# A change to a kernel

A Trainium2 kernel in raw Bass. Each change is traced through the code before it is run; then its result is given, and at the end why.

## The inputs

From the reference program:

~~~python
D_MODEL = 1024
BATCH = 1
SEQ = 512
DEPTH = 2
N_A_LAYERS = DEPTH // 2
N_B_LAYERS = DEPTH - N_A_LAYERS
CONV_WIDTH = 31
N_HEADS = 16
HEAD_DIM = D_MODEL // N_HEADS
D_FF = 4 * D_MODEL
D_PLE = 256
Q_BLOCK = 128
EPS = 1e-6
NEG_BIG = -1e30
DEPTH_2 = 1
LRU_WIDTH = 512
LRU_HEADS = 8
LRU_HEAD_DIM = LRU_WIDTH // LRU_HEADS
LRU_CONV = 4
LRU_C = 8.0
MOBA_HEADS = 8
MOBA_HEAD_DIM = 64
MOBA_WIDTH = MOBA_HEADS * MOBA_HEAD_DIM
MOBA_BLOCK = 256
MOBA_TOPK = 3
MOBA_Q_CHUNK = 16
MEM_LEN = 256
XATTN_HEADS = 4
XATTN_HEAD_DIM = 128
XATTN_WIDTH = XATTN_HEADS * XATTN_HEAD_DIM
N_BRANCH = 3
IN_COLS = 2 * LRU_WIDTH + 3 * MOBA_WIDTH + XATTN_WIDTH + N_BRANCH * D_MODEL
D_FF_2 = 3 * D_MODEL
FFN_CONV = 3
NORM_EPS = 1e-6
_drawn_inputs = setup_inputs
def setup_inputs(seed=0):
    out = dict(first_inputs(seed))
    for name, value in second_inputs(seed + 1).items():
        if name != "x":
            out[name + "_2"] = value
    return out
def setup_inputs(seed=0):
    import zlib
    import numpy as np
    out = dict(_drawn_inputs(seed))
    spreads = {}
    factors = {'mix_norm': 2.74,
     'conv_b_pw1': 5.219,
     'conv_b_dw': 2.767,
     'conv_ln_b': 5.596,
     'kv_norm': 4.45,
     'ple_norm': 8.0,
     'mix_norm_gain_2': 3.655,
     'lru_b_a_2': 29.157,
     'lru_b_x_2': 8.0,
     'mem_norm_gain_2': 8.0,
     'ffn_norm_gain_2': 10.471,
     'ffn_conv_b_2': 29.439,
     'final_norm_gain_2': 22.872,
     'lru_conv_b_2': 3.156}
    for name, (base, spread) in spreads.items():
        noise = np.random.default_rng([zlib.crc32(name.encode()), seed]).standard_normal(out[name].shape)
        drawn = base * np.exp(spread * noise) if base else spread * noise
        out[name] = __import__('jax').numpy.asarray(drawn.astype(out[name].dtype))
    for name, factor in factors.items():
        out[name] = (out[name] * factor).astype(out[name].dtype)
    return out
~~~

## The kernel

This version passes the check below. Parts that the changes do not touch are left out, as marked.

~~~python
from contextlib import ExitStack
import concourse.bass as bass
from concourse import mybir
F32 = mybir.dt.float32
F32R = mybir.dt.float32r
BF16 = mybir.dt.bfloat16
ALU = mybir.AluOpType
ACT = mybir.ActivationFunctionType
AX = mybir.AxisListType
P = 128
S = 512
D = 1024
KB = D // P
QB = S // P
SLAB = 16 * P
PART = SLAB // 2
RING = 4
AHEAD = RING - 1
# ... lines 19 to 23 left out
HALF = 512
# ... lines 25 to 40 left out
class Pos:
    def __init__(self, const, step=0, i=0):
        self.const, self.step, self.i = const, step, i
    def at(self, d=0):
        return self.const + d + self.step * self.i
    def slot(self, ring, d=0):
        return (self.const + d) % ring
    def turns(self, ring, d=0):
        assert self.step % ring == 0
        return (self.const + d) // ring + (self.step // ring) * self.i
    def plus(self, d):
        return Pos(self.const + d, self.step, self.i)
# ... lines 53 to 57 left out
    def at(self, b, t):
        return self.base + self.steps.index((b, t)) + 1
# ... lines 60 to 66 left out
def build(nc, hbm, out):
    led = Ledger()
    rows_of, freed_at, slab_at = [], [], []
    def phase(slabs=0, blks=0, rows=8, src=0, tiles=4, **more):
        at = {"slab": led.take("slab", slabs), "blk": led.take("blk", blks)}
        of = rows if isinstance(rows, list) else [rows] * slabs
        slab_at.extend(src + s // 2 for s in range(0, slabs))
        b = at["blk"]
        for s, r in enumerate(of):
            b += 8 // r if r else tiles * (1 - s % 2)
            freed_at.append(b)
        rows_of.extend(of)
        at.update({k: led.take(k, n) for k, n in more.items()})
        return at
# ... lines 81 to 89 left out
    ln = phase(split=8, norm=1)
    pw2 = phase(slabs=8, src=12, blks=8, split=8, sq=8, acc=7, norm=1, stat=1)
    ffn, gate = [None, None], [None, None]
    def plan_ffn(l):
        src = (16, 69)[l]
        ffn[l] = phase(slabs=64, blks=64, src=src, full=32, split=40, sq=8, acc=7, norm=1, stat=1)
        gate[l] = phase(slabs=8, src=src + 33, blks=8, sg=8, gm=8, hg=8, split=8 if l == 0 else 0, sq=8, acc=7, norm=1, stat=1)
    plan_ffn(0)
    kvsplit = phase(split=8)
    gq = phase(slabs=8, blks=8, src=53)
    gk = phase(slabs=8, blks=8, src=57)
    gv = phase(slabs=8, blks=16, rows=0, src=61)
    fox = phase(split=8, step=64, weighted=64, pt=64, pv=32)
    wo = phase(slabs=8, src=65, blks=8, split=8, sq=8, acc=7, norm=1, stat=1)
    plan_ffn(1)
    fin = phase(split=8, norm=1, stat=1)
    gqx = phase(slabs=4, blks=4, src=106)
# ... lines 107 to 114 stand in the diff
    gvm = phase(slabs=4, blks=8, rows=0, src=122)
    br[0] = phase(slabs=12, blks=16, rows=branch_rows, src=124, sg=8, gm=8)
    mob = phase(split=4, step=32, weighted=32, pt=32, pv=16)
    br[1] = phase(slabs=12, blks=16, rows=branch_rows, src=130, sg=8, gm=8)
    mrg = phase(split=8)
    wout = phase(slabs=8, src=136, blks=8, split=8, sq=8, acc=7, norm=1, stat=1)
    ffn2 = phase(slabs=72, src=140, blks=72, full=24, split=24, sq=8, acc=7, norm=1, stat=1)
    NS = led.count["slab"]
    assert sorted(slab_at[::2]) == list(range(NS // 2))
    with ExitStack() as ctx:
        def sb(name, shape, dt=F32, where=ctx):
            return where.enter_context(nc.sbuf_tensor(name, shape, dt))
        def sem(name):
            return ctx.enter_context(nc.semaphore(name))
        with ExitStack() as early:
            b_hi = sb("b_hi", [P, KB, S], F32R, early)
            b_lo = sb("b_lo", [P, KB, S], F32R, early)
        kT, rest_of_b = sb("kT", [P, KB, S]), sb("rest_of_b", [P, KB, S])
        a_hi, a_lo = sb("a_hi", [P, KB, S], F32R), sb("a_lo", [P, KB, S], F32R)
        A, B = (a_hi, a_lo), (b_hi, b_lo)
# ... lines 135 to 140 left out
        T = sb("T", [P, 4, S])
        U = sb("U", [P, 2, S])
        acc_sq, sqb = sb("acc_sq", [P, S]), sb("sqb", [P, 2, S])
        rstd, var = sb("rstd", [P, S]), sb("var", [P, S])
# ... lines 145 to 149 left out
        sp = sb("sp", [P, 8, 4])
# ... lines 151 to 166 left out
        with ExitStack() as lc:
            merged = sb("merged", [P, KB, S], F32, lc)
            with ExitStack() as c1:
                qx = sb("qx", [P, 4, S], F32, c1)
            with ExitStack() as c2:
                xap = sb("xap", [P, 4, S + 3], F32, c2)
                ga = sb("ga", [P, 4, S], F32, c2)
                xc = sb("xc", [P, 4, S], F32, c2)
                wga, wgx = sb("wga", [P, 4, P], F32, c2), sb("wgx", [P, 4, P], F32, c2)
            with ExitStack() as c3:
                qm, vm = sb("qm", [P, 4, S], F32, c3), sb("vm", [P, QB, HALF], F32, c3)
# ... lines 178 to 181 left out
        km = mkv[:, :].rearrange("p (c s) -> p c s", c=4)
# ... lines 183 to 200 left out
        gp = ctx.enter_context(nc.psum_tensor("gp", [P, 4, S], F32))
        ms = ctx.enter_context(nc.psum_tensor("ms", [P, 4, S], F32))
# ... lines 203 to 205 left out
        w_hi_done, w_lo_done = sem("w_hi_done"), sem("w_lo_done")
        blk_done = sem("blk_done")
        evac = [sem(f"evacuated{i}") for i in range(4)]
        hi_done, lo_done = sem("hi_done"), sem("lo_done")
        x_ready = [sem(f"x_ready{i}") for i in range(4)]
        par_ready, mem_ready = sem("par_ready"), sem("mem_ready")
        p_ready, wf_ready, wg_ready = sem("p_ready"), sem("wf_ready"), sem("wg_ready")
        const_ready, wf_zero, wg_zero, pad_zero = sem("const_ready"), sem("wf_zero"), sem("wg_zero"), sem("pad_zero")
        sq_done, acc_done, stat_done, var_done, rstd_done = (
# ... lines 215 to 225 left out
        sg_done = sem("sigmoid_done")
# ... lines 227 to 229 left out
        gm_done, hg_done = sem("gated"), sem("h_gated")
        h_done = sem("h_done")
# ... lines 232 to 239 left out
        xa_c, l_gate, l_act, l_chain, l_y = (
            sem("xa_conv"), sem("lru_gate_mm"), sem("lru_act"), sem("lru_chain"), sem("lru_y"))
# ... lines 242 to 246 left out
        def col(name, k, n=1):
            return par[:, COL[name] + k:COL[name] + k + n]
# ... lines 249 to 262 left out
        def _(q):
            def slab(pos, first):
                s = pos.slot(2)
                if not first:
                    q.wait_ge(w_lo_done, Pos(2 * pos.const, 2 * pos.step, pos.i).at(-2))
# ... lines 268 to 271 left out
            def slabs(a, b):
                while a < 2:
                    slab(Pos(a), True)
                    a += 1
                while b > a:
                    n = 1
                    while a + n < b and slab_at[2 * (a + n)] == slab_at[2 * a] + n:
                        n += 1
                    if n % 2 or n < 4:
                        slab(Pos(a), False)
                        a += 1
                        continue
                    with q.Fori(0, n // 2) as i:
                        slab(Pos(a, 2, i), False)
                        slab(Pos(a + 1, 2, i), False)
                    a += n
# ... lines 288 to 303 left out
            q.wait_ge(hg_done, gate[0]["hg"] + 8)
# ... lines 305 to 307 left out
            q.dma_start(negc_hbm, T[0:16, 3]).then_inc(f_stored, 16)
# ... lines 309 to 312 left out
                for hh in range(2):
                    r = 2 * j + hh
                    q.dma_start(fbias[:, r % 4], negc_hbm[r:r + 1, :].broadcast_to([P, S])).then_inc(bias_ready[r % 4], 16)
            fox_bias(0)
            fox_bias(1)
            slabs(gv["slab"] // 2 + 2, wo["slab"] // 2 + 3)
            for j in range(2, 8):
                fox_bias(j)
# ... lines 321 to 333 stand in the diff
                q.dma_start(o_v[:, 2 * c:2 * c + 2], h[:, 2 * c:2 * c + 2]).then_inc(stored, 16)
            q.wait_ge(stored, 64)
        @block.gpsimd
        def _(g):
            g.memset(ident[:], 0.0).then_inc(const_ready, 1)
            g.memset(identb[:], 0.0).then_inc(const_ready, 1)
            g.memset(tri[:], 0.0).then_inc(const_ready, 1)
            g.memset(inv_d[:], 1.0 / D).then_inc(const_ready, 1)
# ... lines 342 to 348 left out
            def slab(pos):
                src, at = part(pos)
                g.wait_ge(w_hi_done, pos.at(1))
                g.tensor_tensor(at(w_lo), src, f32(at(w_hi)), ALU.subtract).then_inc(w_lo_done, 1)
            def slabs(a, b):
                while a < b:
                    n = 1
                    while a + RING * n <= b and rows_of[a:a + RING] * n == rows_of[a:a + RING * n]:
                        n += 1
                    n -= 1
                    if n > 1:
                        with g.Fori(0, n) as i:
                            for s in range(RING):
                                slab(Pos(a + s, RING, i))
                        a += RING * n
                    else:
                        slab(Pos(a))
                        a += 1
            def add_taps(i, after):
                for n, (s, t) in enumerate(pool_w[i].steps):
# ... lines 369 to 371 left out
                    g.tensor_tensor(pool_sum[:, s], pool_sum[:, s], sqb[:, s], ALU.add).then_inc(pool_conv, 1)
# ... lines 373 to 382 left out
            slab(Pos(17))
            p_low(1)
            add_taps(2, {2: [18], 4: [19], 6: [20], 9: [21], 11: [22]})
            slab(Pos(23))
            g.wait_ge(m_hi, 1)
            g.tensor_tensor(M[1], mem_raw[:], f32(M[0]), ALU.subtract).then_inc(m_lo, 1)
            add_taps(3, {3: [24], 5: [25], 7: [26], 9: [27], 12: [28], 13: [29]})
            slabs(pw2["slab"] + 2, gq["slab"] + AHEAD)
# ... lines 391 to 402 stand in the diff
            g.tensor_copy(dist[:], dist[:].bitcast(dt_i)).then_inc(dist_ready, 1)
            last = gvm["blk"] + 7
            g.wait_ge(evac[3], last // 4 + 1)
            def mob_bias(j):
                if j >= 2:
                    g.wait_ge(biased, mob["step"] + 8 * (j - 1))
                for hh in range(2):
                    r = 2 * j + hh
                    g.tensor_tensor(mbias[:, r % 4], dist[:], col("slope", r).broadcast_to([P, S]), ALU.mult).then_inc(mb_ready, 1)
# ... lines 412 to 419 left out
            g.wait_ge(lo_done, mrg["split"] + 8)
            g.memset(gpad[:, :, 0:2], 0.0).then_inc(pad_zero, 1)
            slabs(ffn2["slab"], NS)
        def wait_blk(eng, pos, c):
            eng.wait_ge(blk_done, pos.at(c + 1))
        def wait_evac(eng, pos, c):
            eng.wait_ge(evac[pos.slot(4, c)], pos.turns(4, c) + 1)
        @block.tensor
        def _(pe):
            def free_bank(pos, c):
                b = pos.slot(4, c)
                if pos.const + c >= 4:
                    pe.wait_ge(evac[b], pos.turns(4, c))
                return b
# ... lines 434 to 437 left out
            def slab_ws(sp_, bp, x, k0=0, kk=8, n=S, ready=None, hook=None):
                s = sp_.slot(RING)
                cc = 8 // kk
                pe.wait_ge(w_lo_done, sp_.at(1))
                for c in range(cc):
                    b = free_bank(bp, c)
                    for k in range(kk):
                        if ready is not None and c == 0:
                            pe.wait_ge(lo_done, ready.at(k + 1))
                        at = (k * cc + c) * P
                        m = three(gp[:, b, 0:n], w_hi[:, s, at:at + P], w_lo[:, s, at:at + P],
                                  x[0][:, k0 + k, 0:n], x[1][:, k0 + k, 0:n], k == 0, k == kk - 1)
                    m.then_inc(blk_done, 1)
                    if hook and c == 0:
                        hook()
            def slab_xs(sp_, bp, x, tiles):
                pe.wait_ge(w_lo_done, sp_.at(2))
# ... lines 455 to 462 left out
            def gemm(at, x, n_slabs=8, hook=None, ready=None):
                a = 0
                if hook or ready is not None:
                    for a in range(RING):
                        slab_ws(Pos(at["slab"] + a), Pos(at["blk"] + a), x,
                                ready=Pos(ready) if a == 0 else None, hook=hook if a == 0 else None)
                    a = RING
                if n_slabs - a == RING:
                    for s in range(a, n_slabs):
                        slab_ws(Pos(at["slab"] + s), Pos(at["blk"] + s), x)
                elif n_slabs > a:
# ... lines 474 to 491 stand in the diff
            def col_stats():
                for t in range(QB):
                    m = pe.matmul(ms[:, 1, t:t + 1], acc_sq[:, t * P:t * P + P], inv_d[:, 0:1],
                                  start=True, stop=True, skip_group_check=True)
                m.then_inc(col_stat, 1)
            pe.wait_ge(const_ready, 7)
            def memory_stat():
                pe.wait_ge(msq_done, 1)
                pe.wait_ge(u_done, 1)
                for k in range(8):
                    m = pe.matmul(ms[:, 1, 0:MEM], inv_d[:], mem_sq[:, k], start=(k == 0), stop=(k == 7))
# ... lines 503 to 509 left out
            def pair(i, hook=None):
                for s in range(4):
                    slab_ws(Pos(pw1[i]["slab"] + s), Pos(pw1[i]["blk"] + s), A, ready=Pos(x0["split"]) if i == s == 0 else None,
                            hook=hook if s == 0 else None)
# ... lines 514 to 528 left out
            def mean(k):
                pe.wait_ge(conv_done, conv_end(k // 2, k % 2))
                return pe.matmul(ms[:, 1, :], inv_d[:], big[:, k], start=(k == 0), stop=(k == 7), skip_group_check=True)
            pe.wait_ge(mcol_done, 1)
            for k in range(6):
                mean(k)
            for s in range(2):
                slab_xs(Pos(memkv["slab"] + 4 + 2 * s), Pos(memkv["blk"] + 4 + 2 * s), M, 2)
            mean(6)
            mean(7).then_inc(mean_done, 1)
# ... lines 539 to 547 stand in the diff
                gemm(f, X, ready=src["split"], hook=lambda: stat(f, src["acc"] + 7))
                with pe.Fori(0, 3) as i:
                    for s in range(16):
                        down = s < 8
                        slab_ws(Pos(f["slab"] + 8 + s, 16, i), Pos(f["blk"] + 8 + s, 16, i),
                                H_ if down else X, ready=Pos(f["split"], 8, i) if s == 0 else None)
                for s in range(8):
                    slab_ws(Pos(f["slab"] + 56 + s), Pos(f["blk"] + 56 + s), H_, ready=Pos(f["split"] + 24) if s == 0 else None)
                gemm(gate[l], X, ready=f["split"] + 32, hook=lambda: stat(gate[l], f["acc"] + 7))
            ffn_layer(0, A, B)
# ... lines 558 to 564 stand in the diff
                m = three(ms[:, 2, :], wf_hi[:, k], wf_lo[:, k], a_hi[:, k], a_lo[:, k], k == 0, k == 7)
            m.then_inc(f_stat, 1)
            gemm(gk, A)
            with pe.Fori(0, 2) as i:
                for s in range(2):
                    slab_xs(Pos(gv["slab"] + 2 * s, 4, i), Pos(gv["blk"] + 4 * s, 8, i), A, 4)
            def attention(at, n, s_read, n_of, scores, v_of, vw, burst, lag):
                t0, per = at["step"], len(n_of)
# ... lines 573 to 592 left out
                def O_(pos, j):
                    pe.wait_ge(o_done, at["o"] + pos - t0 + per)
                    if j:
                        pe.wait_ge(lo_done, at["split"] + j)
# ... lines 597 to 620 left out
                pe.wait_ge(lo_done, at["split"] + n)
            def head_attention(at, n, queries, keys, values, before):
# ... lines 623 to 645 left out
                def V_(i):
                    j, qb = divmod(i, 4)
                    pe.wait_ge(pt_copied, at["pt"] + 2 * i + 2)
                    if qb == 0 and j >= 2:
                        pe.wait_ge(lo_done, at["split"] + j - 1)
# ... lines 651 to 665 left out
            gemm(wo, A, ready=fox["split"])
            ffn_layer(1, B, A)
            def c_stats():
                stat(gqx, gate[1]["acc"] + 7)
                pe.wait_ge(fin_acc, 7)
                pe.matmul(ms[:, 2, :], inv_d[:], acc_fin[:], start=True, stop=True).then_inc(stat_done, 1)
                for n, sums in enumerate((acc_sq[:], acc_fin[:])):
                    for t in range(QB):
# ... lines 674 to 685 stand in the diff
                    sl, bl = at["slab"] + 6 * half, at["blk"] + 8 * half
                    for s in range(4):
# ... lines 688 to 713 stand in the diff
            with pe.Fori(0, 2) as i:
                for s in range(24):
                    slab_ws(Pos(f["slab"] + 16 + s, 24, i), Pos(f["blk"] + 16 + s, 24, i),
                            A if s < 8 else B, ready=Pos(f["split"], 8, i) if s == 0 else None)
            for s in range(8):
                slab_ws(Pos(f["slab"] + 64 + s), Pos(f["blk"] + 64 + s), A, ready=Pos(f["split"] + 16) if s == 0 else None)
            stat(None, f["acc"] + 7)
        @block.scalar
        def _(act):
            def next_w(pos):
# ... lines 724 to 727 left out
                act.wait_ge(raw_ready[s // 2], 16 * (pos.turns(RING, AHEAD) + 1))
# ... lines 729 to 731 left out
                act.activation(at(w_hi), src, ACT.Copy).then_inc(w_hi_done, 1)
            def next_of(at, s):
                next_w(Pos(at["slab"] + s))
# ... lines 735 to 739 left out
            def prep(c, X, gain, at, ready):
                ready()
                square(c, at)
                act.activation(X[0][:, c], h[:, c], ACT.Copy, scale=col(gain, c)).then_inc(hi_done, 1)
            def finish_norm(at):
                act.wait_ge(var_done, at["norm"] + 1)
                act.activation(rstd[:], var[:], ACT.Sqrt).then_inc(rstd_done, 1)
            def finish_col(n):
                act.wait_ge(col_var, n + 1)
                act.activation(rcol[:], colv[:], ACT.Sqrt).then_inc(col_done, 1)
            act.wait_ge(raw_ready[0], 16)
            for s in range(2):
                src, at = part(Pos(s))
                act.activation(at(w_hi), src, ACT.Copy).then_inc(w_hi_done, 1)
            act.wait_ge(par_ready, 16)
            for c in range(8):
                act.wait_ge(x_ready[c // 2], 16)
                act.activation(A[0][:, c], h[:, c], ACT.Copy, scale=col("mix0", c)).then_inc(hi_done, 1)
# ... lines 758 to 761 left out
            act.activation(at(w_hi), src, ACT.Copy).then_inc(w_hi_done, 1)
# ... lines 763 to 767 left out
            def p_high(l):
# ... lines 769 to 771 left out
                act.activation(p_hi0[:], p_raw0[:], ACT.Copy).then_inc(p_hi_done, 1)
            def sigmoid(i, s):
                wait_evac(act, Pos(pw1[i]["blk"]), 2 * s + 1)
                act.activation(T[:, 2 * s + 1], T[:, 2 * s + 1], ACT.Sigmoid, bias=col("b_g1", 2 * i + s)).then_inc(sg_done, 1)
# ... lines 776 to 793 left out
            def projected(l, half):
# ... lines 795 to 797 left out
                for c in range(4 * half, 4 * half + 4):
                    wait_blk(act, bp, c)
                    act.activation(proj_sb[:, c], gp[:, bp.slot(4, c)], ACT.Copy).then_inc(evac[bp.slot(4, c)], 1)
# ... lines 801 to 905 left out
            for s in range(8):
# ... lines 907 to 912 left out
                if s == 4:
                    act.wait_ge(wf_ready, 16)
                    act.wait_ge(wf_zero, 2)
                    act.activation(wf_hi[:, :, 0:16], wf[:], ACT.Copy).then_inc(wf_hi_done, 1)
            for s in range(8):
                next_of(gk, s)
                if s == 0:
                    act.wait_ge(f_v, 2)
                    act.activation(T[0:16, 2], T[0:16, 1], ACT.Exp, scale=-1.0).then_inc(f_exp, 1)
# ... lines 922 to 924 left out
            def attention(at, X, k0, n, per, exp, pt_w, stats, lag):
# ... lines 926 to 931 left out
                def C_(pos, s):
# ... lines 933 to 935 left out
                    act.activation(probT[s % 4][:, 0:pt_w[s]], ms[:, 2 + s % 2, 0:pt_w[s]], ACT.Copy).then_inc(pt_copied, 1)
                def H_(j):
                    act.wait_ge(ot_done, at["unit"] + j + 1)
                    act.activation(X[0][:, k0 + j], gp[:, 2], ACT.Copy).then_inc(hi_done, 1)
# ... lines 940 to 952 left out
            def head_attention(at, X, k0, n):
# ... lines 954 to 960 left out
                def C_(s):
# ... lines 962 to 965 left out
                    act.activation(probT[s % 4][:, 0:w], ms[:, 2 + s % 2, 0:w], ACT.Copy).then_inc(pt_copied, 1)
                def H_(j):
                    act.wait_ge(pv_done, at["pv"] + 4 * (j + 1))
                    act.activation(X[0][:, k0 + j], gp[:, 2 + j % 2], ACT.Copy).then_inc(hi_done, 1)
# ... lines 970 to 981 left out
            act.activation(sp[:, 1], sp[:, 0], ACT.Exp, scale=-1.0).then_inc(sp_e, 1)
            ffn_layer(1, B, A)
            for s in range(4):
                next_of(gqx, s)
                if s == 0:
                    act.wait_ge(var_done, fin["norm"] + 1)
                    act.activation(rstd[:], T[:, 1], ACT.Sqrt).then_inc(rstd_done, 1)
                    finish_col(1)
                    act.activation(var[:], var[:], ACT.Sqrt).then_inc(rstd_done, 1)
            def x_exp(s):
                return act.activation(prob[:, s % 4, 0:MEM], ms[:, s % 2, 0:MEM], ACT.Exp,
                                      bias=nmax[:, s % 4:s % 4 + 1], accum_out=rsum[:, s % 4:s % 4 + 1])
            attention(xat, B, 4, 4, 4, x_exp, [MEM] * 4, 4, 3)
            def branch(n):
                at = br[n]
                for half in range(2):
                    bp = Pos(at["blk"] + 8 * half)
                    for s in range(6):
                        next_of(at, 6 * half + s)
# ... lines 1001 to 1007 stand in the diff
                wait_evac(act, Pos(gxg["blk"] + 4), j)
# ... lines 1009 to 1040 stand in the diff
            def gu(sp_, gl, fu, k):
                next_w(sp_)
                if not sp_.step and k == 0:
                    finish_norm(wout)
                next_w(sp_.plus(1))
                act.wait_ge(g_chain, gl.at(3 * (k + 1)))
                i = gl.i
                bias = col("cb", k) if not gl.step else par[:, bass.ds(COL["cb"] + 8 + k + 8 * i, 1)]
                act.activation(T[:, k % 2], T[:, k % 2], ACT.Gelu_apprx_tanh, bias=bias).then_inc(gelu_done, 1)
                act.wait_ge(full, fu.at(k + 1))
                act.activation(a_hi[:, k], U[:, k % 2], ACT.Copy).then_inc(hi_done, 1)
# ... lines 1052 to 1064 left out
        def _(v):
            def tt(o, a, b, op):
                return v.tensor_tensor(o, a, b, op)
            def stt(o, a, s, b, op0, op1):
                return v.scalar_tensor_tensor(o, a, s, b, op0, op1)
            def low(at, n, o, full_ap, hi):
                v.wait_ge(hi_done, at + n + 1)
                tt(o, full_ap, f32(hi), ALU.subtract).then_inc(lo_done, 1)
            def low_h(at, k, X, gain):
                v.wait_ge(hi_done, at["split"] + k + 1)
                stt(X[1][:, k], h[:, k], col(gain, k), f32(X[0][:, k]), ALU.mult, ALU.subtract).then_inc(lo_done, 1)
            def add_square(at, k):
# ... lines 1077 to 1081 left out
                tt(acc_sq[:], acc_sq[:], sqb[:, k % 2], ALU.add).then_inc(acc_done, 1)
            def prep(at, k, X, gain, soff=0):
                v.wait_ge(hi_done, at["split"] + soff + k + 1)
                stt(X[1][:, k], h[:, k], col(gain, k), f32(X[0][:, k]), ALU.mult, ALU.subtract).then_inc(lo_done, 1)
                add_square(at, k)
            def finish_var(at):
                v.wait_ge(eps_done, at["norm"] + 1)
                v.reciprocal(var[:], var[:]).then_inc(var_done, 1)
            def norm(at):
                v.wait_ge(stat_done, at["stat"] + 1)
                if at["norm"]:
                    v.wait_ge(rstd_done, at["norm"])
                v.tensor_scalar(var[:], ms[:, 0], EPS, None, ALU.add).then_inc(eps_done, 1)
                finish_var(at)
            def norm_col(n):
                v.wait_ge(col_stat, n + 1)
                v.tensor_scalar(colv[:], ms[:, 1, 0:QB], EPS, None, ALU.add).then_inc(col_eps, 1)
                v.wait_ge(col_eps, n + 1)
                v.reciprocal(colv[:], colv[:]).then_inc(col_var, 1)
            def scaled(o, bp, c):
                wait_blk(v, bp, c)
                b = bp.slot(4, c)
                tt(o, gp[:, b], rstd[:], ALU.mult).then_inc(evac[b], 1)
            v.wait_ge(par_ready, 16)
            tt(fin_gain[:], col("final1", 0, KB), col("mix2", 0, KB), ALU.mult).then_inc(fin_gain_done, 1)
            for s in range(2):
                src, at = part(Pos(s))
                v.wait_ge(w_hi_done, s + 1)
                tt(at(w_lo), src, f32(at(w_hi)), ALU.subtract).then_inc(w_lo_done, 1)
# ... lines 1111 to 1115 left out
            v.wait_ge(rstd_done, 1)
            v.wait_ge(pad_zero, 1)
            def out_a(i, s):
# ... lines 1119 to 1121 left out
                tt(ms[:, 1 + s], gp[:, b], rstd[:], ALU.mult).then_inc(evac[b], 1)
            def out_g(i, s):
                scaled(T[:, 2 * s + 1], Pos(pw1[i]["blk"]), 2 * s + 1)
            def make_u(i, s):
                bp, c = Pos(pw1[i]["blk"]), 2 * i + s
                v.wait_ge(sg_done, c + 1)
# ... lines 1128 to 1362 left out
            def head_attention(at, X, k0, n, bias_of, ready):
# ... lines 1364 to 1383 left out
                def L_(j):
                    v.wait_ge(hi_done, at["split"] + j + 1)
                    tt(X[1][:, k0 + j], gp[:, 2 + j % 2], f32(X[0][:, k0 + j]), ALU.subtract).then_inc(lo_done, 1)
# ... lines 1387 to 1417 left out
            v.wait_ge(stat_done, fin["stat"] + 1)
            v.wait_ge(rstd_done, gate[1]["norm"])
            v.tensor_scalar(var[:], ms[:, 0], EPS, None, ALU.add).then_inc(eps_done, 1)
            finish_var(gate[1])
            v.wait_ge(var_done, gate[1]["norm"] + 1)
            tt(T[:, 1], ms[:, 2], var[:], ALU.mult).then_inc(fin_chain, 1)
            v.wait_ge(fin_chain, 1)
            v.tensor_scalar(T[:, 1], T[:, 1], EPS, None, ALU.add).then_inc(eps_done, 1)
            v.wait_ge(eps_done, fin["norm"] + 1)
            v.reciprocal(T[:, 1], T[:, 1]).then_inc(fin_chain, 1)
            v.wait_ge(fin_chain, 2)
            tt(T[:, 1], T[:, 1], var[:], ALU.mult).then_inc(var_done, 1)
            v.wait_ge(col_stat, 2)
            v.tensor_scalar(colv[:], ms[:, 1, 0:QB], EPS, None, ALU.add).then_inc(col_eps, 1)
# ... lines 1432 to 1434 left out
            tt(colv2[:], ms[:, 1, QB:2 * QB], colv[:], ALU.mult).then_inc(fin_chain, 1)
            v.wait_ge(fin_chain, 4)
            v.tensor_scalar(colv2[:], colv2[:], EPS, None, ALU.add).then_inc(fin_chain, 1)
# ... lines 1438 to 1440 left out
            tt(colv[:], colv[:], colv2[:], ALU.mult).then_inc(col_var, 1)
            v.wait_ge(rstd_done, fin["norm"])
            for k in range(4):
                bp = Pos(gqx["blk"])
                wait_blk(v, bp, k)
                stt(qx[:, k], gp[:, bp.slot(4, k)], float(P) ** -0.5, rstd[:], ALU.mult, ALU.mult).then_inc(evac[bp.slot(4, k)], 1)
# ... lines 1447 to 1449 left out
            def branch(n, last=False):
                at = br[n]
                for half in range(2):
                    bp = Pos(at["blk"] + 8 * half)
                    if n != 2 and half:
                        v.wait_ge(gm_done, at["gm"] + 4)
                    for c in range(4):
                        scaled(T[:, c], bp, c)
                    for c in range(4):
                        v.wait_ge(sg_done, at["sg"] + 4 * half + c + 1)
                        wait_blk(v, bp, 4 + c)
                        b, m = bp.slot(4, 4 + c), merged[:, 4 * half + c]
                        if n == 2:
                            tt(m, gp[:, b], T[:, c], ALU.mult).then_inc(evac[b], 1)
                        else:
# ... lines 1465 to 1475 stand in the diff
            for j in range(4):
                scaled(ga[:, j], Pos(gxg["blk"] + 4), j)
                for t in range(4):
                    src = xap[:, j, t:t + S]
                    if t == 0:
                        wait_evac(v, Pos(gxg["blk"]), j)
                        m = v.tensor_scalar(xc[:, j], src, col("lru_w", j), col("lru_b", j), ALU.mult, ALU.add)
                    else:
                        v.wait_ge(xa_c, 4 * j + t)
                        m = stt(xc[:, j], src, col("lru_w", 4 * t + j), xc[:, j], ALU.mult, ALU.add)
                    m.then_inc(xa_c, 1)
            lch = [0]
            def link_l(ins):
# ... lines 1489 to 1528 stand in the diff
                if k < 8:
                    add_h(Pos(wout["blk"]), k)
                if k >= 1:
                    prep(wout, k - 1, B, "ffn2")
            f = ffn2
            norm(wout)
            v.wait_ge(rstd_done, wout["norm"] + 1)
            v.wait_ge(pad_zero, 3)
            def gu(bp, gl, ge, spl, k, w_of):
# ... lines 1538 to 1540 left out
                v.tensor_scalar(T[:, g], gpad[:, g, 0:S], w_of(k, 0), None, ALU.mult).then_inc(g_chain, 1)
                for t in range(1, 3):
                    v.wait_ge(g_chain, gl.at(3 * k + t))
                    stt(T[:, g], gpad[:, g, t:t + S], w_of(k, t), T[:, g], ALU.mult, ALU.add).then_inc(g_chain, 1)
# ... lines 1545 to 1547 left out
                tt(U[:, g], T[:, 2 + g], T[:, g], ALU.mult).then_inc(full, 1)
# ... lines 1549 to 1566 left out
            v.wait_ge(rstd_done, f["norm"] + 1)
            for k in range(8):
                stt(h[:, k], h[:, k], col("final2", k), rstd[:], ALU.mult, ALU.mult).then_inc(out_ready, 1)
# ... lines 1570 to 1573 left out
def _slabs(i):
# ... lines 1575 to 1602 left out
    def branch(n):
        for half in range(2):
            c = 6 * HALF + n * D + half * HALF
            plain(w, c, c + HALF)
            plain(i["w_branch_2"][0, n], half * HALF, (half + 1) * HALF, rows=4)
# ... lines 1608 to 1660 left out
~~~

## The check

Each version is built for the chip and then run in the instruction-level simulator with its race detector on. The run must end, and the outputs must be finite and agree with the reference within bounds. A version can fail by a data race, a semaphore race, a deadlock, NaN or inf, wrong values, a read of memory that it has not written, or a refusal by the build. The simulator fills memory that was never written with NaN and refuses most reads of bytes that still belong to an earlier tile.

## Change 1, to the kernel above

~~~diff
--- before.py
+++ after.py
@@ -107,8 +107,8 @@
     xat = phase(split=4, step=16, unit=4, pt=16, pv=16, o=16)
     br = [None] * 3
     branch_rows = [8, 8, 8, 8, 4, 4] * 2
+    gxg = phase(slabs=8, blks=8, src=114)
     br[2] = phase(slabs=12, blks=16, rows=branch_rows, src=108, sg=8)
-    gxg = phase(slabs=8, blks=8, src=114)
     lru = phase(split=4)
     gqm = phase(slabs=4, blks=4, src=118)
     gkm = phase(slabs=4, blks=4, src=120)
@@ -321,13 +321,13 @@
             q.wait_ge(lo_done, fox["split"] + 8)
             q.wait_ge(proj_stored[1], 16)
             q.dma_start(big1[:], proj_hbm[1]).then_inc(proj_back, 16)
-            slabs(wo["slab"] // 2 + 3, br[2]["slab"] // 2 + 3)
+            slabs(wo["slab"] // 2 + 3, gxg["slab"] // 2 + 3)
             for t, name in ((wga, "w_a"), (wgx, "w_x")):
                 q.wait_ge(wg_zero, 2)
                 for hh in range(2):
                     q.dma_start(t[64 * hh:64 * hh + 64, :, 64 * hh:64 * hh + 64],
                                 hbm[name][:, hh].rearrange("j i o -> i j o")).then_inc(wg_ready, 16)
-            slabs(br[2]["slab"] // 2 + 3, NS // 2)
+            slabs(gxg["slab"] // 2 + 3, NS // 2)
             o_v = out
             for c in range(4):
                 q.wait_ge(out_ready, 2 * (c + 1))
@@ -391,12 +391,12 @@
             g.wait_ge(hg_done, gate[0]["hg"] + 8)
             g.memset(f32(wf_hi[:]), 0.0).then_inc(wf_zero, 1)
             g.memset(f32(wf_lo[:]), 0.0).then_inc(wf_zero, 1)
-            slabs(gq["slab"] + AHEAD, br[2]["slab"] + AHEAD)
+            slabs(gq["slab"] + AHEAD, gxg["slab"] + AHEAD)
             g.wait_ge(lo_done, xat["split"] + 4)
             g.memset(wga[:], 0.0).then_inc(wg_zero, 1)
             g.memset(wgx[:], 0.0).then_inc(wg_zero, 1)
             g.memset(xap[:, :, 0:3], 0.0).then_inc(pad_zero, 1)
-            slabs(br[2]["slab"] + AHEAD, br[1]["slab"])
+            slabs(gxg["slab"] + AHEAD, br[1]["slab"])
             g.wait_ge(lo_done, lru["split"] + 4)
             g.iota(dist[:].bitcast(dt_i), pattern=[[1, S]], base=-3 * P, channel_multiplier=-1).then_inc(dist_ready, 1)
             g.wait_ge(dist_ready, 1)
@@ -474,18 +474,26 @@
                     with pe.Fori(0, (n_slabs - a) // RING) as i:
                         for s in range(a, a + RING):
                             slab_ws(Pos(at["slab"] + s, RING, i), Pos(at["blk"] + s, RING, i), x)
-            def first_two(at, x, ready):
+            def first_blocks(at, x, ready, n=2, hook=None, hook_k=8):
                 sp_, bp = Pos(at["slab"]), Pos(at["blk"])
-                pe.wait_ge(w_lo_done, sp_.at(2))
-                banks = [free_bank(bp, c) for c in range(2)]
+                banks = [free_bank(bp, c) for c in range(n)]
                 for k in range(8):
+                    if k == hook_k:
+                        hook()
                     pe.wait_ge(lo_done, ready + k + 1)
-                    for c in range(2):
+                    for c in range(n):
+                        if k == 0:
+                            pe.wait_ge(w_lo_done, sp_.at(c + 1))
                         s = sp_.slot(RING, c)
                         m = three(gp[:, banks[c], :], w_hi[:, s, k * P:k * P + P], w_lo[:, s, k * P:k * P + P],
                                   x[0][:, k], x[1][:, k], k == 0, k == 7)
                         if k == 7:
                             m.then_inc(blk_done, 1)
+                if hook and hook_k == 8:
+                    hook()
+            def rest_of(at, x, a, n):
+                for s in range(a, n):
+                    slab_ws(Pos(at["slab"] + s), Pos(at["blk"] + s), x)
             def stat(at, src_ready):
                 pe.wait_ge(acc_done, src_ready)
                 pe.matmul(ms[:, 0, :], inv_d[:], acc_sq[:], start=True, stop=True).then_inc(stat_done, 1)
@@ -539,9 +547,8 @@
             for k in range(8):
                 pe.wait_ge(csq_done, k + 1)
                 pe.matmul(ms[:, 2, :], inv_d[:], sqb[:, k % 2], start=(k == 0), stop=(k == 7)).then_inc(cvar_done, 1)
-            first_two(pw2, B, ln["split"])
-            for s in range(2, 8):
-                slab_ws(Pos(pw2["slab"] + s), Pos(pw2["blk"] + s), B)
+            first_blocks(pw2, B, ln["split"])
+            rest_of(pw2, B, 2, 8)
             def ffn_layer(l, X, H_):
                 f = ffn[l]
                 src = pw2 if l == 0 else wo
@@ -558,7 +565,8 @@
             def kv_stats():
                 stat(gq, gate[0]["acc"] + 7)
                 col_stats()
-            gemm(gq, B, ready=gate[0]["split"], hook=kv_stats)
+            first_blocks(gq, B, gate[0]["split"], hook=kv_stats)
+            rest_of(gq, B, 2, 8)
             pe.wait_ge(lo_done, kvsplit["split"] + 8)
             pe.wait_ge(wf_split, 1)
             for k in range(8):
@@ -674,12 +682,21 @@
                         m = pe.matmul(ms[:, 1, QB * n + t:QB * n + t + 1], sums[:, t * P:t * P + P], inv_d[:, 0:1],
                                       start=True, stop=True, skip_group_check=True)
                 m.then_inc(col_stat, 1)
-            gemm(gqx, A, n_slabs=4, ready=fin["split"], hook=c_stats)
+            first_blocks(gqx, A, fin["split"], n=3, hook=c_stats, hook_k=6)
+            rest_of(gqx, A, 3, 4)
             for c in range(4):
                 wait_evac(pe, Pos(gqx["blk"]), c)
             def x_scores(j, s):
                 pe.matmul(ms[:, s % 2, 0:MEM], qx[:, j, s * P:s * P + P], mk[:, j, :], start=True, stop=True).then_inc(scored, 1)
             attention(xat, 4, exped, [2] * 4, x_scores, lambda j, s, kb: mv[:, kb, j * P:j * P + P], P, 1, 3)
+            def lru_gates(j):
+                if j == 0:
+                    pe.wait_ge(wg_ready, 64)
+                pe.wait_ge(xa_c, 4 * (j + 1))
+                if j:
+                    pe.wait_ge(l_act, 4 * j - 2)
+                pe.matmul(ms[:, 0, :], wga[:, j], xc[:, j], start=True, stop=True).then_inc(l_gate, 1)
+                pe.matmul(ms[:, 1, :], wgx[:, j], xc[:, j], start=True, stop=True).then_inc(l_gate, 1)
             def branch(n, k0, ysplit, kn, late=4):
                 at = br[n]
                 for half in range(2):
@@ -688,26 +705,24 @@
                         if s == late and not half:
                             pe.wait_ge(lo_done, ysplit + kn)
                         slab_ws(Pos(sl + s), Pos(bl + s), A)
+                        if n == 2 and s == 1:
+                            lru_gates(2 * half)
                     pe.wait_ge(lo_done, ysplit + kn)
                     for s in range(2):
                         slab_ws(Pos(sl + 4 + s), Pos(bl + 4 + 2 * s), B, k0=k0, kk=4)
+                        if n == 2 and s == 0:
+                            lru_gates(2 * half + 1)
+            gemm(gxg, A)
             branch(2, 4, xat["split"], 4)
-            gemm(gxg, A)
-            pe.wait_ge(wg_ready, 64)
-            for j, (at, s) in enumerate(((gqm, 0), (gqm, 1), (gkm, 0), (gkm, 1))):
-                pe.wait_ge(xa_c, 4 * (j + 1))
-                if j:
-                    pe.wait_ge(l_act, 4 * j - 2)
-                pe.matmul(ms[:, 0, :], wga[:, j], xc[:, j], start=True, stop=True).then_inc(l_gate, 1)
-                pe.matmul(ms[:, 1, :], wgx[:, j], xc[:, j], start=True, stop=True).then_inc(l_gate, 1)
-                for c in range(2):
-                    slab_ws(Pos(at["slab"] + 2 * s + c), Pos(at["blk"] + 2 * s + c), A)
+            gemm(gqm, A, n_slabs=4)
+            gemm(gkm, A, n_slabs=4)
             for s in range(2):
                 slab_xs(Pos(gvm["slab"] + 2 * s), Pos(gvm["blk"] + 4 * s), A, 4)
             branch(0, 0, lru["split"], 4)
             head_attention(mob, 4, qm, km, vm, Pos(br[0]["blk"] + 12))
             branch(1, 4, mob["split"], 4, late=2)
-            gemm(wout, A, ready=mrg["split"])
+            first_blocks(wout, A, mrg["split"])
+            rest_of(wout, A, 2, 8)
             f = ffn2
             src = wout
             gemm(f, B, n_slabs=16, ready=src["split"], hook=lambda: stat(f, src["acc"] + 7))
@@ -1001,7 +1016,6 @@
                         if s < 4:
                             wait_evac(act, bp, s)
                             act.activation(T[:, s], T[:, s], ACT.Sigmoid).then_inc(sg_done, 1)
-            branch(2)
             for s in range(8):
                 next_of(gxg, s)
             for j in range(4):
@@ -1009,32 +1023,54 @@
                 act.activation(ga[:, j], ga[:, j], ACT.Gelu_apprx_tanh).then_inc(gelu_done, 1)
             def lru_hi(j):
                 act.wait_ge(l_y, j + 1)
-                act.activation(b_hi[:, j], U[:, 0], ACT.Copy).then_inc(hi_done, 1)
-            for j, (at, s) in enumerate(((gqm, 0), (gqm, 1), (gkm, 0), (gkm, 1))):
-                next_of(at, 2 * s)
+                act.activation(b_hi[:, j], ms[:, 3], ACT.Copy).then_inc(hi_done, 1)
+            def lru_act(j):
                 if j:
                     act.wait_ge(l_chain, 7 * j)
-                    lru_hi(j - 1)
                 for r, b in ((0, "lru_ba"), (1, "lru_bx")):
                     act.wait_ge(l_gate, 2 * j + r + 1)
-                    act.activation(T[:, r], ms[:, r], ACT.Sigmoid, bias=col(b, j)).then_inc(l_act, 1)
+                    act.activation(km[:, r], ms[:, r], ACT.Sigmoid, bias=col(b, j)).then_inc(l_act, 1)
                 act.wait_ge(l_act, 4 * j + 1)
                 if j == 0:
                     act.wait_ge(sp_chain, SP_OPS)
-                act.activation(T[:, 2], T[:, 0], ACT.Tanh, scale=sp[:, 7, j:j + 1]).then_inc(l_act, 1)
+                else:
+                    act.wait_ge(l_y, j)
+                act.activation(ms[:, 2], km[:, 0], ACT.Tanh, scale=sp[:, 7, j:j + 1]).then_inc(l_act, 1)
                 act.wait_ge(l_act, 4 * j + 3)
-                act.activation(T[:, 3], T[:, 2], ACT.Sqrt).then_inc(l_act, 1)
-                next_of(at, 2 * s + 1)
-            next_of(gvm, 0)
+                if j:
+                    act.wait_ge(lo_done, lru["split"] + j)
+                act.activation(ms[:, 3], ms[:, 2], ACT.Sqrt).then_inc(l_act, 1)
+            def gate_sigmoid(half, s):
+                wait_evac(act, Pos(br[2]["blk"] + 8 * half), s)
+                act.activation(T[:, s], T[:, s], ACT.Sigmoid).then_inc(sg_done, 1)
+            for half in range(2):
+                for s in range(2):
+                    next_of(br[2], 6 * half + s)
+                    if half and s == 0:
+                        lru_hi(1)
+                    gate_sigmoid(half, s)
+                next_of(br[2], 6 * half + 2)
+                lru_act(2 * half)
+                next_of(br[2], 6 * half + 3)
+                for s in range(2, 4):
+                    gate_sigmoid(half, s)
+                next_of(br[2], 6 * half + 4)
+                lru_hi(2 * half)
+                next_of(br[2], 6 * half + 5)
+                lru_act(2 * half + 1)
+            next_of(gqm, 0)
             lru_hi(3)
-            next_of(gvm, 1)
-            next_of(gvm, 2)
-            next_of(gvm, 3)
+            for s in range(1, 4):
+                next_of(gqm, s)
+            for at in (gkm, gvm):
+                for s in range(4):
+                    next_of(at, s)
             branch(0)
             head_attention(mob, B, 4, 4)
             branch(1)
             for k in range(8):
-                act.wait_ge(gm_done, br[1]["gm"] + 8)
+                if k >= 4:
+                    act.wait_ge(gm_done, br[1]["gm"] + k + 1)
                 act.activation(a_hi[:, k], merged[:, k], ACT.Copy).then_inc(hi_done, 1)
             add_and_prep(wout, B, "ffn2")
             f = ffn2
@@ -1465,11 +1501,8 @@
                             tt(T[:, c], gp[:, b], T[:, c], ALU.mult).then_inc(evac[b], 1)
                             wait_evac(v, bp, 4 + c)
                             tt(m, m, T[:, c], ALU.add).then_inc(gm_done, 1)
-            v.wait_ge(lo_done, fin["split"] + 8)
-            v.wait_ge(rstd_done, fin["norm"] + 1)
-            for n in range(KB):
-                stt(h[:, n], h[:, n], col("final1", n), var[:], ALU.mult, ALU.mult).then_inc(h_done, 1)
-            branch(2)
+                        if n == 1 and half:
+                            low(mrg["split"], c, a_lo[:, c], merged[:, c], a_hi[:, c])
             v.wait_ge(pad_zero, 2)
             for j in range(4):
                 scaled(xap[:, j, 3:], Pos(gxg["blk"]), j)
@@ -1489,40 +1522,68 @@
                 lch[0] += 1
                 ins.then_inc(l_chain, 1)
                 v.wait_ge(l_chain, lch[0])
-            for j in range(4):
+            def lru_root(j):
                 v.wait_ge(l_act, 4 * j + 3)
                 if j:
                     v.wait_ge(lo_done, lru["split"] + j)
-                link_l(v.tensor_scalar(U[:, 0], T[:, 2], 1.0, None, ALU.add))
+                link_l(v.tensor_scalar(U[:, 0], ms[:, 2], 1.0, None, ALU.add))
                 link_l(v.reciprocal(U[:, 0], U[:, 0]))
-                link_l(v.tensor_scalar(T[:, 0], U[:, 0], 2.0, -1.0, ALU.mult, ALU.add))
+                link_l(v.tensor_scalar(km[:, 2], U[:, 0], 2.0, -1.0, ALU.mult, ALU.add))
+            def lru_input(j):
                 v.wait_ge(l_act, 4 * j + 4)
-                link_l(tt(T[:, 3], T[:, 3], U[:, 0], ALU.mult))
-                link_l(stt(T[:, 3], T[:, 3], 2.0, T[:, 1], ALU.mult, ALU.mult))
-                link_l(tt(T[:, 3], T[:, 3], xc[:, j], ALU.mult))
-                link_l(v.tensor_tensor_scan(U[:, 1], T[:, 0], T[:, 3], 0.0, ALU.mult, ALU.add))
+                link_l(tt(ms[:, 3], ms[:, 3], U[:, 0], ALU.mult))
+                link_l(stt(ms[:, 3], ms[:, 3], 2.0, km[:, 1], ALU.mult, ALU.mult))
+                link_l(tt(ms[:, 3], ms[:, 3], xc[:, j], ALU.mult))
+            def lru_scan(j):
+                link_l(v.tensor_tensor_scan(ms[:, 2], km[:, 2], ms[:, 3], 0.0, ALU.mult, ALU.add))
                 v.wait_ge(gelu_done, j + 1)
-                tt(U[:, 0], U[:, 1], ga[:, j], ALU.mult).then_inc(l_y, 1)
-                if j == 0:
-                    v.wait_ge(xa_c, 16)
-                for k in range(2 * (j % 2), 2 * (j % 2) + 2):
-                    if j < 2:
-                        bp = Pos(gqm["blk"])
-                        wait_blk(v, bp, k)
-                        b = bp.slot(4, k)
-                        stt(qm[:, k], gp[:, b], 0.125, rstd[:], ALU.mult, ALU.mult).then_inc(evac[b], 1)
-                    else:
-                        scaled(km[:, k], Pos(gkm["blk"]), k)
-                low(lru["split"], j, b_lo[:, j], U[:, 0], b_hi[:, j])
-            v.wait_ge(lo_done, lru["split"] + 4)
+                tt(ms[:, 3], ms[:, 2], ga[:, j], ALU.mult).then_inc(l_y, 1)
+            def lru_low(j):
+                low(lru["split"], j, b_lo[:, j], ms[:, 3], b_hi[:, j])
+            def gate_in(half, c):
+                scaled(T[:, c], Pos(br[2]["blk"] + 8 * half), c)
+            def gate_out(half, c):
+                bp = Pos(br[2]["blk"] + 8 * half)
+                v.wait_ge(sg_done, br[2]["sg"] + 4 * half + c + 1)
+                wait_blk(v, bp, 4 + c)
+                b = bp.slot(4, 4 + c)
+                tt(merged[:, 4 * half + c], gp[:, b], T[:, c], ALU.mult).then_inc(evac[b], 1)
+            for half in range(2):
+                gate_in(half, 0)
+                gate_in(half, 1)
+                lru_root(2 * half)
+                gate_in(half, 2)
+                lru_input(2 * half)
+                gate_in(half, 3)
+                lru_scan(2 * half)
+                gate_out(half, 0)
+                lru_low(2 * half)
+                gate_out(half, 1)
+                lru_root(2 * half + 1)
+                gate_out(half, 2)
+                lru_input(2 * half + 1)
+                gate_out(half, 3)
+                lru_scan(2 * half + 1)
+                lru_low(2 * half + 1)
+            for k in range(4):
+                bp = Pos(gqm["blk"])
+                wait_blk(v, bp, k)
+                b = bp.slot(4, k)
+                stt(qm[:, k], gp[:, b], 0.125, rstd[:], ALU.mult, ALU.mult).then_inc(evac[b], 1)
+            for k in range(4):
+                scaled(km[:, k], Pos(gkm["blk"]), k)
             v.wait_ge(col_done, 2)
             v_blocks(gvm, vm, 2)
+            v.wait_ge(lo_done, fin["split"] + 8)
+            v.wait_ge(rstd_done, fin["norm"] + 1)
+            for n in range(KB):
+                stt(h[:, n], h[:, n], col("final1", n), var[:], ALU.mult, ALU.mult).then_inc(h_done, 1)
             branch(0)
             v.wait_ge(gm_done, br[0]["gm"] + 8)
             head_attention(mob, B, 4, 4, lambda r, qb, w: mbias[:, r % 4, 3 * P - qb * P:3 * P - qb * P + w],
                            lambda r: v.wait_ge(mb_ready, r + 1))
             branch(1)
-            for k in range(8):
+            for k in range(4, 8):
                 low(mrg["split"], k, a_lo[:, k], merged[:, k], a_hi[:, k])
             v.wait_ge(h_done, 8)
             for k in range(9):
~~~

### Trace

1. Hunks in order.
- Plan: `gxg` is taken before `br[2]`, so its slab and blk bases precede.
- sync and gpsimd: the range ends `br[2]["slab"]` become `gxg["slab"]`.
- PE: `first_two` becomes `first_blocks` (n, hook, hook_k) plus `rest_of`, used by pw2, gq, gqx and wout.
- PE: `lru_gates` (ms banks 0 and 1, `l_gate`) moves inside branch 2; gxg precedes it, and gqm and gkm become plain gemms.
- ACT: branch 2 and LRU are interleaved; scratch moves from T to `km[:, 0:2]` and ms banks 2 and 3; the `gm_done` wait is dropped for merged chunks 0-3.
- DVE: the same interleave with `km[:, 2]`, ms 2 and 3, and U; the h scaling moves after `v_blocks(gvm, vm, 2)`; `low` for merge chunks 0-3 moves into branch 1.

2. Plan against issue order. PE issues gqx, gxg, br2, gqm, gkm, gvm. The bases are taken in that order, so `blk_done`, `evac` and ring slots agree. `src=114` and `src=108` keep the HBM location, and `slab_at` carries it to the DMA loop. The sorted assert sees the same set. gxg has 8 slabs and 8 blocks, so later bases are unchanged. gpsimd groups by `rows_of`, which follows the new order. Closed.

3. Does the wg load block the weights? gpsimd stops at gxg+2, waits for `lo_done` xat+4, then increments `wg_zero` twice. sync has loaded pairs through gxg//2+2, which covers slabs to gxg+5. ACT's gqx calls prepare only gqx+3 to gqx+6, which is gxg+2. Cross-attention needs no further slab, so both waits clear. Four DMAs give `wg_ready` 64.

4. `first_blocks`. With n=3, gqx fills gp banks 0-2 and waits for `sp_.at(1..3)`, slabs that the AHEAD of 3 has prepared before ACT enters gqx. `hook_k=6` calls `c_stats` before chunk 6; it waits for acc and `fin_acc` totals, which come from h chunks and not from gqx blocks. Its outputs are ms 0, 1 and 2, while the open groups are in gp. Three groups in three banks never share a zero region. For gq the hook runs after block 1, before any gq block is evacuated with rstd, so rstd can be formed. `rest_of` then takes banks 3 or 2 onward with ordinary `free_bank`. Closed by `pe.wait_ge(evac[b], pos.turns(4, c))`.

5. Is an old value in km still needed? km is a four-chunk view of mkv, and cross-attention has mk and mv to read, so overlap with them is assumed. ACT's first km write waits for `l_gate` 1, which PE increments after the attention matmuls; the Trainium skill's TensorE page states that matmuls complete in program order. DVE writes `km[:, 2]` after `l_act` 3, later still. The final `scaled(km[:, k], ...)` follows `lru_low(3)`, which waits for ACT's last copy. Closed.

6. LRU j=0 by hand. PE: br2 slabs 0 and 1, then gates 0 after `xa_c` 4. ACT: sigmoids into km 0 and 1 (`l_act` 1, 2), tanh km0 to ms2 (3), sqrt ms2 to ms3 (4). DVE: gate_in 0, gate_in 1, root (wait 3), gate_in 2, input (wait 4), gate_in 3, scan. Chain total is 3+3+1=7, which matches `7 * j`. `l_y` becomes 1. DVE goes to gate_out 0, which needs block 4; PE's slab 4 needs only xat and the bank freed by gate_in 0. ACT's `lru_hi(0)` gives hi, and `lru_low(0)` gives lo lru+1.

7. j=1. Gates 1 come after slab 4 with `l_act` 2. `lru_act(1)` waits for `l_chain` 7, `l_gate` 3 and 4, `l_y` 1, then `lo_done` lru+1. All were signalled in step 6. DVE's gate_out 1, root 1 (`l_act` 7), gate_out 2, input 1 (8), gate_out 3, scan 1, low 1 need hi lru+2. ACT gives that in half 1 after `next_of(br[2], 6)`, before `gate_sigmoid(1, 0)`. That sigmoid needs DVE's gate_in after low 1. No cycle.

8. j=2 and 3. Block 8 waits for the evacuation of block 4 by gate_out(0, 0), already issued. Gates 2 wait for `l_act` 6, set by the sigmoids of j=1; gates 3 for 10. After `lru_act(3)`, `next_of(gqm, 0)` prepares gqm+3 and needs slab br2+11 consumed; its blocks 14 and 15 use banks 2 and 3, freed from blocks 10 and 11 by gate_in. Then `lru_hi(3)` runs and `lru_low(3)` clears. No deadlock.

9. New PSUM operands. `tensor_tensor_scan(ms2, km2, ms3)`, `tt(ms3, ms2, ga)` and `tt(ms3, ms3, xc)` each have a single PSUM input, and all are fp32, as the PSUM page requires. The input `stt` takes ms3 and km1. Legal.

10. Rewrites of ms2 and ms3. Does tanh j overwrite the scan result? It waits for `l_y` j, after the ga product read ms2. Does sqrt j overwrite y? It waits for `lo_done` lru+j, after both `lru_hi` and `lru_low` read ms3. The mob attention writes ms again only after br0, where PE waits for lru+4. Ordered.

11. Two engines on one bank? After `l_act` 4j+3, ACT's sqrt reads ms2 while DVE's `tensor_scalar(U[:, 0], ms[:, 2], 1.0, ...)` reads it too. Nothing orders these two reads. The PSUM page says that concurrent ACT and DVE reads of one bank and quadrant raise a collision on silicon. No value changes through memory order, so a detector that pairs reads with writes stays quiet; whether this check counts read against read is not settled by the printed lines. This stays a risk.

12. Other removals. qm is written after the whole LRU; xap's last readers are DVE's own convolutions, with `xa_c` 16 met through gates 3. vm may cover ga, whose last read precedes `l_y` 4 and hence `lru_low(3)`. The h scaling still reads var before any later `norm`, and `h_done` 8 is still waited for.

13. Merge chunks 0-3. ACT copies merged 0-3 with no `gm_done` wait. In half 1 each ACT sigmoid waits for an `evac` that DVE gives after `v.wait_ge(gm_done, at["gm"] + 4)`, so these chunks are final. The same `evac` waits cover blocks 0-3 of half 1, so all reads of A are over; slabs 4 and 5 read B. DVE's `low` c waits for hi mrg+c+1; ACT reaches it after preparing wout+2, which needs slab br1+10. PE runs that from banks freed by the half's scaled calls. No cycle. Chunks 4-7 keep gm+k+1.

14. Weighing. No deadlock, stale read or wrong count was found. The riskiest new access is ms2 and ms3 as shared scratch; its writes close at `act.wait_ge(l_y, j)` and `act.wait_ge(lo_done, lru["split"] + j)`. The unordered pair of reads in step 11 is the one way left to fail, as a bank conflict. The forecast is a pass.

Verdict before the run: it passes the check (chance of passing: 72 in 100).

### Result

The version failed with a data race.

~~~text
PsumBankConflict: PSUM bank conflict (core 0): Activation READ(ms) and the earlier DVE READ(ms) both use PSUM bank 6, partitions 0-31, and nothing orders them: the earlier instruction is DVE instruction #1105 and engine Activation is only synchronized with DVE instructions through #1104.
Prior Instruction I-13974 : DVE TensorScalarPtr wait:S[lru_act]>=3 out=[dt.float32@U_set:[[1024, 128], [1, 512]]] in=[dt.float32@ms_set+1024:[[2048, 128], [1, 512]], 1] op0=AluOpType.add reverse0=False op1=AluOpType.bypass reverse1=False apply_transpose=False is_tensor_scalar_addr=False is_scalar_tensor_tensor=False is_tensor_tensor_scan=False negate_second_output=False  update:S[lru_chain]++1
Current Instruction I-10964 : ACT Activation wait:S[lru_act]>=3 out=[dt.float32@ms_set+1536:[[2048, 128], [1, 512]]] in=[dt.float32@ms_set+1024:[[2048, 128], [1, 512]], 0, 1, 0] func=ActivationFunctionType.Sqrt  update:S[lru_act]++1
~~~

## Trying a fix

Step 11 found this: both reads use `ms[:, 2]`, bank 6, and both wait only for `lru_act` 3. ACT's `Sqrt` knows DVE through #1104, one short of #1105, the `ALU.add` into `U[:, 0]`. The repair needs an edge from that add's `l_chain` increment to `Sqrt`, for each `j`.

~~~diff
--- before.py
+++ after.py
@@ -1038,4 +1038,5 @@
                 act.activation(ms[:, 2], km[:, 0], ACT.Tanh, scale=sp[:, 7, j:j + 1]).then_inc(l_act, 1)
                 act.wait_ge(l_act, 4 * j + 3)
+                act.wait_ge(l_chain, 7 * j + 1)
                 if j:
                     act.wait_ge(lo_done, lru["split"] + j)
~~~

Each chunk makes seven chain increments, and the add is the first, so `7 * j + 1` orders `Sqrt` behind it. DVE's path to that add needs only sigmoids, `lru_hi` copies and the tanh, all earlier in ACT's program, so no cycle appears. Later chain increments follow the counted one. The other accesses to `ms` banks 2 and 3 alternate through `l_act`, `l_y`, `hi_done` and `lo_done`. The remaining risk is a hidden fault around left-out lines or overlaid tensors. Chance of passing: 84 in 100.

The patched version passed the check.

The run confirms that with `act.wait_ge(l_chain, 7 * j + 1)` nothing else in this check fails; the patched version was not run on a chip. The patch cures the fault and gives up the overlap of Sqrt with DVE's add. DVE waiting for `l_act` 4j+4 before the add would also order them. The forecast's "needs only sigmoids" is false: `gate_in` and `gate_out` also wait for PE's blocks. ACT prepares the weights of those blocks in `next_of` calls that stand before the patched wait in its program, so the conclusion that no cycle appears holds.

## Why change 1 failed

The deciding rule is that a read against a read counts when two engines use one PSUM bank and quadrant. The check's message and the Trainium skill's PSUM page both give it. The common wait for the Tanh orders neither reader against the other. Before the change the Tanh result lay in `T[:, 2]`, in SBUF, so the same pair was harmless.

A chip could return wrong data: that page reports `PSUM_COLLISION` and mostly wrong data for simultaneous reads.

The trace in hindsight. Step 11 found the pair, then went wrong at "a detector that pairs reads with writes stays quiet". That leaned towards a check that looks only at memory order, although the same sentence left the question open. The PSUM page it cited says that two such reads collide, and the check lists a data race apart from wrong values. Together with the two waits on `4 * j + 3` that was enough to establish the hazard before the run; that this check reports it is shown by the message. Step 14 then called the pair "the one way left to fail" and still forecast a pass.

Step 9 tested the new PSUM operands for legality only, not for a second engine on the bank.

The recounted values hold: chain total 7, `l_act` thresholds 3 and 4 at j=0 and 7 and 8 at j=1, gate waits 2, 6 and 10. The chain total also fixes the threshold `7 * j + 1` of the patched version. Three harmless slips stand in the trace: step 6 says that PE's slab 4 "needs only xat and the bank freed by gate_in 0", but with `kk=4` that slab makes two blocks, its second block needs the bank freed by `gate_in` 1, and the slab also waits for its weights; step 7 says that all of its waits were signalled in step 6, but `l_gate` 3 and 4 come from gates 1 in step 7 itself, and step 13 says that chunks 4-7 "keep gm+k+1", but the wait before the change was `br[1]["gm"] + 8`.

To carry over. When a change moves scratch from SBUF to PSUM, list every pair of accesses from two different engines among TensorE, ScalarE and VectorE to one bank and 32-partition quadrant, reads against reads included, and require that waits order the one access after the other; a common wait on the producer does not.
